# A change to a kernel

A Trainium2 kernel in Tile. Each change is traced through the code before it is run; then its result is given, and at the end why.

## The inputs

From the reference program:

~~~python
D_MODEL = 1024
BATCH = 1
SEQ = 1024
DEPTH = 1
DEC_BATCH = 1
DEC_SEQ = 64
PAST_LEN = 512
CHUNK = 64
Q_BLOCK = 128
NORM_EPS = 1e-6
SSM_D_INNER = 2 * D_MODEL
SSM_HEAD_DIM = 64
SSM_HEADS = SSM_D_INNER // SSM_HEAD_DIM
SSM_GROUPS = 4
SSM_HEADS_PER_GROUP = SSM_HEADS // SSM_GROUPS
SSM_D_STATE = 128
SSM_CONV = 4
SSM_CONV_DIM = SSM_D_INNER + 2 * SSM_GROUPS * SSM_D_STATE
DT_MIN = 1e-3
DT_MAX = 1e-1
ATT_HEADS = 8
ATT_HEAD_DIM = 64
ATT_QK_WIDTH = 2 * ATT_HEADS * ATT_HEAD_DIM
ATT_V_WIDTH = ATT_HEADS * 2 * ATT_HEAD_DIM
ROPE_THETA = 500000.0
ROT_DIM = ATT_HEAD_DIM // 4
D_FF = 2816
FFN_CONV = 3
IN_SIZES = (SSM_D_INNER, SSM_CONV_DIM, SSM_HEADS, ATT_QK_WIDTH, ATT_QK_WIDTH, ATT_V_WIDTH, D_MODEL, D_MODEL)
IN_WIDTH = sum(IN_SIZES)
kernel_name = "hybrid_ssd_diffattn_convffn_stream_step"
~~~

The reference program's inputs, by name, type and shape:

~~~text
x_prompt: float32 [1, 1024, 1024]
x_sample: float32 [1, 64, 1024]
cache_k: float32 [1, 1, 512, 16, 64]
cache_v: float32 [1, 1, 512, 8, 128]
state_ssm: float32 [1, 1, 32, 64, 128]
state_ssm_conv: float32 [1, 1, 3, 3072]
state_ffn_conv: float32 [1, 1, 2, 2816]
norm_mix_w: float32 [1, 1024]
w_in: float32 [1, 1024, 10272]
ssm_conv_w: float32 [1, 4, 3072]
ssm_conv_b: float32 [1, 3072]
ssm_dt_bias: float32 [1, 32]
ssm_a_log: float32 [1, 32]
ssm_d: float32 [1, 32]
ssm_norm_w: float32 [1, 2048]
q_norm_w: float32 [1, 64]
k_norm_w: float32 [1, 64]
lambda_q1: float32 [1, 64]
lambda_k1: float32 [1, 64]
lambda_q2: float32 [1, 64]
lambda_k2: float32 [1, 64]
subln_w: float32 [1, 128]
w_branch_ssm: float32 [1, 2048, 1024]
w_branch_attn: float32 [1, 1024, 1024]
w_out: float32 [1, 1024, 1024]
norm_ffn_w: float32 [1, 1024]
w_up: float32 [1, 1024, 5632]
ffn_conv_w: float32 [1, 3, 2816]
ffn_conv_b: float32 [1, 2816]
w_down: float32 [1, 2816, 1024]
~~~

## The kernel

This version passes the check below. Parts that the changes do not touch are left out, as marked.

~~~python
# ... lines 1 to 6 stand in the diff
from concourse._compat import with_exitstack
F32 = mybir.dt.float32
R32 = mybir.dt.float32r
AF = mybir.ActivationFunctionType
ALU = mybir.AluOpType
AX = mybir.AxisListType
PSUM = bass.MemoryType.PSUM
DRAM = bass.MemoryType.DRAM
P = 128
D = 1024
KT = D // P
TP, TS = 1024, 64
T = TP + TS
PAST = 512
WIDE = ((0, 384), (384, 384), (768, 320))
# ... lines 22 to 25 left out
FT = DFF // P
NORM = (128, 256, 192, 192, 192, 128)
LN_EXP = "natural_log_exp_and_others"
DOWN = (8, 6, 8)
QW = T // 4
ROWS = dict(fa=8, fb=8, fu=4, fs=2, fp=3, fh=2)
PARTS = ("b11", "t2", "b21", "t3", "t1", "t4", "b22")
FPADW = 2 + TP + 2 + TS
# ... lines 34 to 40 stand in the diff
QR = 10
QSQ = 1
NXR = 4
NSQ = 3
QUICK = 400
AT = 4
AHEAD_IN = 100
AHEAD = 100
# ... lines 49 to 64 stand in the diff
N_PRM = 836
@with_exitstack
def hybrid_layer(ctx: ExitStack, tc: tile.TileContext, xT, prm, cst, rope, wvd, win, wbs, wba, wout, wup, wdn,
                 ckT, cv, st0, yT, kT, v, ssm, conv, ffn):
    nc = tc.nc
    V, S, G, PE = nc.vector, nc.scalar, nc.gpsimd, nc.tensor
    act = S.activation
    load = nc.sync.dma_start
    dram = ctx.enter_context(tc.tile_pool(name="dram", bufs=1, space=DRAM))
    cp = ctx.enter_context(tc.tile_pool(name="cp", bufs=1))
# ... lines 75 to 80 stand in the diff
    x_sc = scratch("x_sc", [3 * D, T])
    o_sc, y_sc = scratch("o_sc", [2 * D, T]), scratch("y_sc", [2 * D, T])
    z_sc, g_sc = scratch("z_sc", [2 * D, T]), scratch("g_sc", [2 * D, T])
    a_sc = scratch("a_sc", [32, T])
    x1_sc, x2_sc, x3_sc = (scratch(n, [D, T]) for n in ("x1_sc", "x2_sc", "x3_sc"))
    h_sc = scratch("h_sc", [DFF, T])
    par = cp.tile([P, N_PRM], F32, name="par")
    con = cp.tile([P, 4 * P], F32, name="con")
    ident, ones, tri, blk = (con[:, i * P : (i + 1) * P] for i in range(4))
    eps_t = cp.tile([P, 1], F32, name="eps_t")
    V.memset(eps_t, EPS)
    def col(o):
        return par[:, o : o + 1]
    pm = ctx.enter_context(tc.tile_pool(name="pm", bufs=2, space=PSUM))
    more, at_bank = (None, 0), 0
    def acc(w):
        nonlocal at_bank
        pool, n = more
        at_bank = (at_bank + 1) % (n + 2)
        pool, tag = (pool, "mx") if at_bank < n else (pm, "mm")
        t = pool.tile([P, 512], F32, name=tag, tag=tag)
        return t[:, :w]
    wp = tc.alloc_tile_pool(name="wp", bufs=1, side="right")
    xn_pool = tc.alloc_tile_pool(name="xn", bufs=1, side="right")
    xn = [xn_pool.tile([P, KT, T], R32, name=f"xn_{u}") for u in ("hi", "lo")]
    bx = None
    def rows_by_part(name):
        return [[bx.tile([P, KT, w], R32, name=f"{name}_{u}{x}", tag=f"{u}{x}") for u in ("hi", "lo")]
                for x, (c, w) in enumerate(WIDE)]
    extra, turn, ahead, quick = None, 0, AHEAD_IN, QUICK
    def weights(block, k, m, pool=None):
        nonlocal turn
# ... lines 113 to 121 stand in the diff
            S.copy(hi, w)
            V.tensor_tensor(out=lo, in0=w, in1=hi, op=ALU.subtract)
        return hi, lo
    def product(ps, terms):
        n = len(terms)
        for i, (a_hi, a_lo, b_hi, b_lo) in enumerate(terms):
            PE.matmul(ps, a_hi, b_hi, start=i == 0, stop=False)
            PE.matmul(ps, a_hi, b_lo, start=False, stop=False)
            PE.matmul(ps, a_lo, b_hi, start=False, stop=i == n - 1)
    def project(block, evac):
        w_hi, w_lo = weights(block, KT, P)
        for c, w in WIDE:
            ps = acc(w)
            product(ps, [(w_hi[:, k], w_lo[:, k], *(t[:, k, c : c + w] for t in xn)) for k in range(KT)])
            with tc.high_priority(quick or ahead):
                evac(ps, c, w)
            yield
    def branch(stage, side, src, wts, gates, adds, out):
        parts = rows_by_part("b")
        for (c, w), (hi, lo) in zip(WIDE, parts):
# ... lines 142 to 150 left out
        for ms in TURNS:
            wt = [weights(wts[m], KT, P) for m in ms]
            for (c, w), (hi, lo) in zip(WIDE, parts):
                for m, (w_hi, w_lo) in zip(ms, wt):
# ... lines 155 to 159 left out
                    to = beside[0] if beside else side()[:, :w]
# ... lines 161 to 176 left out
    def run(gen):
        for _ in gen:
            pass
    def rstd_of(pool, out, mean, w, tag, scale=1.0, top=384, t=None):
        t = t or [pool.tile([P, top], F32, name=f"{tag}{i}", tag=f"{tag}{i}") for i in range(2)]
        u, r = (x[: out.shape[0], :w] for x in t)
        act(u, mean, AF.Ln, bias=eps_t[: out.shape[0]], scale=scale)
        act(r, u, AF.Exp, scale=-0.5)
        act(u, r, AF.Square, scale=math.sqrt(0.5 * scale))
# ... lines 186 to 194 stand in the diff
    more = s1.enter_context(tc.tile_pool(name="psx", bufs=3, space=PSUM)), 3
# ... lines 196 to 204 stand in the diff
        for x, w in enumerate(NORM):
            xc = nx.tile([P, KT, max(NORM)], F32, name="xc", tag="xc", bufs=3)
            ps = stat(w)
            for k in range(KT):
                load(out=xc[:, k, :w], in_=xT[:, k, c : c + w])
                if x == 0 and k == 3:
# ... lines 211 to 215 left out
            for k in range(KT):
                sq = nx.tile([P, max(NORM)], F32, name="nsq", tag="nsq", bufs=NSQ)
# ... lines 218 to 222 left out
            rs = nx.tile([P, max(NORM)], F32, name="nrs", tag="nrs", bufs=2)
# ... lines 224 to 231 left out
    def staged(name):
        return st.tile([P, 384], F32, name=name, tag="zr", bufs=ZR)
    def values(f, dt=None, pools=(None, None), out=staged):
        m = 256 if dt is None else 272
        w2 = [weights(win[B_V + 2 * f - 4 + u] if dt is None else wvd[2 * f + u], 4, m, pools[u]) for u in range(2)]
        for i in range(9):
            n = min(P, T - i * P)
            ps = acc(m)[:n]
            hi, lo = (t[:, :, P * i : P * i + n] for t in xn)
            product(ps, [(hi[:, k], lo[:, k],
                          w2[k // 4][0][:, k % 4], w2[k // 4][1][:, k % 4]) for k in range(KT)])
            vo = out("vo")[:, :256]
            with tc.high_priority(quick or ahead):
                S.copy(vo[:n], ps[:, :256])
                if dt is not None:
                    V.tensor_tensor(out=dt[:n, i, 16 * f : 16 * f + 16], in0=ps[:, 256:],
                                    in1=par[:n, O_DTB + 16 * f : O_DTB + 16 * f + 16], op=ALU.add)
# ... lines 249 to 318 stand in the diff
            u = dtw
            act(e, u, AF.Abs)
            act(e, e, AF.Exp, scale=-1.0)
            V.tensor_scalar_add(t, e, 2.0)
            V.reciprocal(t, t)
            V.tensor_tensor(out=t, in0=t, in1=e, op=ALU.mult)
            V.tensor_tensor(out=t2, in0=t, in1=t, op=ALU.mult)
# ... lines 326 to 336 left out
            pa = stat(288)
            PE.matmul(pa, tri, flat(da), start=True, stop=True)
            V.tensor_scalar(flat(nacum), pa, -1.0, None, ALU.mult)
            pl = stat(288)
            PE.matmul(pl, ones, flat(da), start=True, stop=True)
            act(flat(decs), pl, AF.Exp)
# ... lines 343 to 349 stand in the diff
                    n = min(P, T - i * P)
                    PE.matmul(pf[:32, i * P - c : i * P - c + n], da[:n, i], tri[:n, :n], start=True, stop=True)
# ... lines 352 to 366 stand in the diff
        return [t[:, half(kh), QW * q : QW * (q + 1)] for t in xn]
    def split(hi, lo, src):
        S.copy(hi, src)
# ... lines 370 to 387 stand in the diff
        yield own(s2)
        yield own(q12)
        G.tensor_tensor(out=q21, in0=q11, in1=q21, op=ALU.subtract)
        yield own(q21)
        t = [wp.tile([P, WMAX], R32, name=n, tag=n, bufs=2) for n in ("w_hi", "w_lo")]
        for i, src in enumerate((s1, q22)):
            hi, lo = (x[:, 512 * i : 512 * i + 512] for x in t)
            split(hi, lo, src)
            yield hi, lo
        G.tensor_tensor(out=s2, in0=q12, in1=s2, op=ALU.subtract)
# ... lines 398 to 450 stand in the diff
            self.t = {}
            self.u1, self.u2 = (couple(mrow("fu", n)) for n in ("u1", "u2"))
        def at(self, r, h):
            if (r, h) not in self.t:
# ... lines 455 to 460 stand in the diff
        def take(self, r, h, s, ps, u):
            t = self.at(r, h)[:, QW * s : QW * (s + 1)]
            if u is None:
                act(t, ps, AF.Silu)
            else:
                V.tensor_tensor(out=t, in0=ps, in1=u[:, s], op=ALU.add)
            if s == 1:
                t = self.at(r, h)[:, : 2 * QW]
                if u is not None:
                    act(t, t, AF.Silu)
                load(out=z_sc[P * self.f[r] : P * (self.f[r] + 1), 2 * QW * h : 2 * QW * (h + 1)], in_=t)
    class Conv(Rows):
        def made(self, r, h):
            t = self.t[r, h]
            if h == 0:
                G.memset(t[:, 0:3], 0.0)
            else:
                o = O_CS + 3 * self.f[r]
                G.tensor_copy(t[:, 483:486], par[:, o : o + 3])
        def take(self, r, h, s, ps, u):
            t = self.at(r, h)
            for o, d, n in ((0, 3 + QW * s, QW),) if (h, s) != (1, 1) else ((0, 3 + QW, 208), (208, 486, 64)):
                if u is None:
                    S.copy(t[:, d : d + n], ps[:, o : o + n])
                else:
                    V.tensor_tensor(out=t[:, d : d + n], in0=ps[:, o : o + n], in1=u[:, s, o : o + n], op=ALU.add)
            if s == 1:
                if h == 0:
                    G.tensor_copy(self.at(r, 1)[:, 0:3], t[:, 544:547])
                    self.convolve(r, 0)
                    if r == 1:
                        self.convolve(r, 1)
                elif r == 0:
                    self.convolve(r, 1)
        def convolve(self, r, h):
            f, t, n = self.f[r], self.at(r, h), 544 + 3 * h
            if h == 1:
                G.tensor_copy(conv_o[:, f, 0:3], t[:, 480:483])
                G.tensor_copy(conv_o[:, f, 3:6], t[:, 547:550])
            cc = mrow("cc", "cc")[:, :n]
            cw = lambda i: col(O_CW + 4 * f + i)
            act(cc, t[:, :n], AF.Identity, bias=col(O_CB + f), scale=cw(0))
            for i in range(1, 4):
                V.scalar_tensor_tensor(cc, t[:, i : i + n], cw(i), cc, ALU.mult, ALU.add)
# ... lines 505 to 512 stand in the diff
            if start:
                banks[key, s] = acc(QW)
            ps, w, b = banks[key, s], left[p], X[PARTS[p], s]
            for k in range(4):
                c = slice(P * k, P * (k + 1))
                for i, (x, y) in enumerate(((0, 0), (0, 1), (1, 0))):
                    PE.matmul(ps, w[x][:, c], b[y][:, k], start=start and k == i == 0, stop=k == 3 and i == 2,
                              skip_group_check=not start)
            return ps
        at = yield
        for _ in range(14):
            p, s = at
            if p == 0:
                S.copy(u1[:, s], pile("a", p, s, True))
            elif p == 1:
                V.tensor_tensor(out=u2[:, s], in0=pile("b", p, s, True), in1=u1[:, s], op=ALU.add)
            elif p == 2:
                to.take(0, 0, s, pile("a", p, s, False), None)
            elif p == 3:
                V.tensor_tensor(out=u1[:, s], in0=pile("b", p, s, False), in1=u1[:, s], op=ALU.add)
            elif p == 4:
                to.take(1, 1, s, pile("c", p, s, True), u1)
            elif p == 5:
                to.take(1, 0, s, pile("d", p, s, True), u1)
            else:
# ... lines 538 to 565 stand in the diff
        for j in tiles:
            def evac(ps, c, w):
                gt = staged("gt")[:, :w]
                act(gt, ps, AF.Tanh, scale=0.5)
# ... lines 570 to 580 stand in the diff
          tc.tile_pool(name="psc", bufs=1, space=PSUM) as psc, tc.tile_pool(name="psa", bufs=1, space=PSUM) as pa):
        def head_tiles(h):
            def fetch(name, n, b, parts):
                t = ak.tile([P, n], R32, name=name, tag=name, bufs=b)
                for lo, src in parts:
                    load(out=t[lo : lo + src.shape[0]].bitcast(F32), in_=src)
                return t
            by_head = lambda d: [d.rearrange("(x h) t -> h x t", h=16)[2 * h + c] for c in range(2)]
            q, k, ck = by_head(q_st), by_head(k_st), by_head(c_st)
# ... lines 590 to 600 left out
        def attend(h, i, tiles, o_t, ssq, s0):
# ... lines 602 to 606 left out
            both = None
            sc = []
            for c in range(2):
                if nk <= 512:
                    if both is None:
                        both = psc.tile([P, 1024], F32, name="sc", tag="sc", bufs=2)
# ... lines 613 to 616 left out
                for a in range(0, nk, 512):
                    b = min(512, nk - a)
                    if i < 8:
                        r_hi, r_lo = kh_t[c][:, a : a + b], kl_t[c][:, a : a + b]
                    elif a == 0:
                        r_hi, r_lo = ch_t[c], cl_t[c]
                    else:
# ... lines 624 to 630 stand in the diff
                    V.tensor_reduce(out=mx[:n, c : c + 1], in_=ps[:n, :nk], axis=AX.X, op=ALU.max, negate=True)
            if both is not None:
                b3 = both.rearrange("p (c k) -> p c k", c=2)
                V.memset(b3[0:64, :, nk - 64 : nk], NEG)
                V.tensor_reduce(out=mx[:n], in_=b3[:n, :, :nk], axis=AX.X, op=ALU.max, negate=True)
            pr = []
            for c in range(2):
                p_t = at.tile([P, 1024], F32, name="p_t", tag="p_t", bufs=4)
                dst = s0[:n, i : i + 1] if c == 0 else sm[:n, 0:1]
                act(p_t[:n, :nk], sc[c][:n, :nk], AF.Exp, bias=mx[:n, c : c + 1], accum_out=dst)
                pr.append(p_t)
# ... lines 642 to 648 stand in the diff
                pt = pa.tile([P, 512], F32, name="pt", tag="pt", bufs=2)
                a4 = at.tile([P, 512], F32, name="a_t", tag="a_t", bufs=AT)
                a_t.append(a4)
                full = 0
                for b in range(b0, min(nb, b0 + 4)):
                    kw = min(P, nk - b * P)
                    PE.transpose(pt[:kw, (b - b0) * P : (b - b0) * P + n], pr[1][:n, b * P : b * P + kw], ident[:n, :n])
# ... lines 656 to 677 left out
        def head_out(h, o_t, ssq, s0):
            ms, rs, t0, t1 = (at.tile([P, 9], F32, name=n, tag=n, bufs=2) for n in ("ms", "ors", "on0", "on1"))
# ... lines 680 to 688 left out
            for b0 in range(0, 9, 4):
                pt = pa.tile([P, 512], F32, name="pt2", tag="pt", bufs=2)
                top = min(9, b0 + 4)
# ... lines 692 to 701 left out
        tiles = head_tiles(0)
# ... lines 703 to 712 left out
        V.tensor_tensor(out=nlam, in0=lam[:, 1:2], in1=lam[:, 0:1], op=ALU.subtract)
        V.tensor_scalar_add(nlam, nlam, -LAMBDA_INIT)
        late = []
        for h in range(8):
            if h:
                tiles = head_tiles(h)
            o_t = at.tile([P, 9, P], F32, name="o_t", tag="o_t", bufs=2)
            ssq = at.tile([P, 9], F32, name="ssq", tag="ssq", bufs=2)
            s0 = at.tile([P, 9], F32, name="s0", tag="s0", bufs=2)
            V.memset(ssq, 1.0)
            V.memset(s0, 1.0)
# ... lines 724 to 743 stand in the diff
            four = slice(4 * P * g, 4 * P * (g + 1))
            for u in range(2):
                load(out=t[:, u, :w], in_=x_sc[P * (16 + 4 * u + g) : P * (17 + 4 * u + g), c : c + w])
            for d, src in ((t[:, 2:, :w], x_sc), (z, z_sc)):
                load(out=d, in_=src[four, c : c + w].rearrange("(j p) t -> p j t", p=P))
            return t[:, 0:2], t[:, 2:6], z
        def front(g, ch, o, bx, xs):
            L = P if ch < 8 else TS
            c0, cs = P * ch, slice(o, o + L)
            h8 = slice(8 * g, 8 * g + 8)
# ... lines 754 to 760 left out
            for j in range(4):
                PE.transpose(tr[:L, P * j : P * (j + 1)], xs[:, j, cs], ident)
            cb = psi.tile([P, 512], F32, name="cb", tag="cb")
            PE.transpose(cb[:L, 0:P], bx[:, 0, cs], ident)
            PE.matmul(cb[:L, P : P + L], bx[:, 0, cs], bx[:, 1, cs], start=True, stop=True)
            b_cb = sp.tile([P, 2 * P], F32, name="b_cb", tag="b_cb", bufs=3)
            S.copy(b_cb[:L, : P + L], cb[:L, : P + L])
# ... lines 768 to 774 stand in the diff
            V.tensor_tensor(out=bc[:L, :, :L], in0=bc[:L, :, :L], in1=b_cb[:L, P : P + L].unsqueeze(1).to_broadcast([L, 8, L]), op=ALU.mult)
            return L, cs, bc, e2, b_cb, xdt, xw
        def back(g, ch, bx, y, state, start, L, cs, bc, e2, b_cb, xdt, xw):
            h8 = slice(8 * g, 8 * g + 8)
            yi = psi.tile([P, 4, P], F32, name="yi", tag="yi")
# ... lines 780 to 811 left out
        def normed(g, c, w, xs, zt, y):
            rows = slice(4 * P * g, 4 * P * (g + 1))
            part = lambda d: d[rows, c : c + w].rearrange("(j p) t -> p j t", p=P)
            ps = psi.tile([P, 512], F32, name="gst", tag="cb")[:, :w]
            PE.matmul(ps, ones, zt[:, 0], start=True, stop=True)
            rs = sp.tile([P, 384], F32, name="grs", tag="grs", bufs=2)[:, :w]
# ... lines 818 to 825 left out
        def scan():
# ... lines 827 to 829 left out
            def begin(i, g, c, w, o):
                return front(g, (c + o) // P, o, *got[i][:2])
            coming = begin(*steps[0])
            for n, (i, g, c, w, o) in enumerate(steps):
                now, coming = coming, begin(*steps[n + 1]) if n + 1 < len(steps) else None
# ... lines 835 to 859 left out
        def side():
            return bs.tile([P, 384], F32, name="b_g", tag="b_r", bufs=BR)
        def branch_tiles():
# ... lines 863 to 866 left out
            bs = tc.alloc_tile_pool(name="bs", bufs=1, side="right")
# ... lines 868 to 871 left out
        bs, filler = None, chain(filler, branch_tiles())
        for i in scan():
            fill(SCAN_STEPS)
        load(out=conv, in_=conv_o)
# ... lines 876 to 879 left out
    def unit(pool, tag):
# ... lines 881 to 893 left out
    rows = tc.alloc_tile_pool(name="rw", bufs=1)
# ... lines 895 to 900 left out
    def row(tag, name, dt=F32):
        return rows.tile([P, 2 * QW + 4 * (tag in ("fb", "fp"))], dt, name=name, tag=tag, bufs=ROWS[tag])
    def couple(t):
        return t[:, : 2 * QW].rearrange("p (a t) -> p a t", a=2)
    def split(hi, lo, src):
        S.copy(hi, src)
        V.tensor_tensor(out=lo, in0=src, in1=hi, op=ALU.subtract)
    x1 = [[] for _ in range(4)]
# ... lines 909 to 911 left out
    def output(m, quarters):
        if quarters[0] != 3:
            kept[m] = weights(wout[m], KT, P)
        w_hi, w_lo = kept[m]
        for q in quarters:
            cs = slice(QW * q, QW * (q + 1))
# ... lines 918 to 929 left out
            else:
                sq = row("fh", "sq")[:, :QW]
                act(sq, x, AF.Square)
                G.tensor_tensor(out=sums[q], in0=sums[q], in1=sq, op=ALU.add)
    def norm(q):
        ps = psf.tile([P, 512], F32, name="st2", tag="st2")[:, :QW]
        PE.matmul(ps, ones, sums[q], start=True, stop=True)
        t = [row("fu", "n2") for _ in range(2)]
        rs = t[1][:, :QW]
# ... lines 939 to 943 left out
    def part(name, s, src):
        hi, lo = B[name, s] = [unit(*at) for at in home[name, s]]
        for j in range(2):
            js = slice(2 * j, 2 * j + 2)
            split(hi[:, js], lo[:, js], src[j])
    def differences(s, eng):
        b11, b21, b12, b22 = x1[s][:2], x1[s][2:], x1[2 + s][:2], x1[2 + s][2:]
        t2 = [couple(row("fs", "t2")) for _ in range(2)]
        for j in range(2):
            eng.tensor_tensor(out=b11[j], in0=b12[j], in1=b11[j], op=ALU.subtract)
        for j in range(2):
            V.tensor_tensor(out=t2[j], in0=b22[j], in1=b11[j], op=ALU.subtract)
        part("t2", s, t2)
        for j in range(2):
            G.tensor_tensor(out=b12[j], in0=b22[j], in1=b12[j], op=ALU.subtract)
        part("t1", s, b11)
        part("t3", s, b12)
        for j in range(2):
            V.tensor_tensor(out=b21[j], in0=b21[j], in1=t2[j], op=ALU.subtract)
        part("t4", s, b21)
        part("b22", s, b22)
    def left_parts(f):
        a = []
        for r in range(2):
            w = wp.tile([P, WMAX], F32, name="w_f", tag="w_f", bufs=2)
# ... lines 969 to 971 left out
        s1, s2 = (row("fs", n)[:, :512] for n in ("ws1", "ws2"))
        G.tensor_tensor(out=s1, in0=q21, in1=q22, op=ALU.add)
        G.tensor_tensor(out=s2, in0=s1, in1=q11, op=ALU.subtract)
# ... lines 975 to 981 left out
        G.tensor_tensor(out=q21, in0=q11, in1=q21, op=ALU.subtract)
        yield own(q21)
        t = [wp.tile([P, WMAX], R32, name=n, tag=n, bufs=2) for n in ("w_hi", "w_lo")]
        for i, src in enumerate((s1, q22)):
# ... lines 986 to 988 left out
        G.tensor_tensor(out=s2, in0=q12, in1=s2, op=ALU.subtract)
        hi, lo = (wp.tile([P, WMAX], R32, name=n, tag=n, bufs=2)[:, :512] for n in ("w_hi", "w_lo"))
# ... lines 991 to 1007 left out
    left = {0: list(left_parts(0))}
    coming = left_parts(1)
# ... lines 1010 to 1016 left out
        hi, lo = (unit(*at) for at in home[name, s])
# ... lines 1018 to 1052 left out
        at = yield
        for _ in range(14):
# ... lines 1055 to 1092 left out
    early = [(p, s) for p in (0, 2) for s in range(2)]
    rest = [[(p, s) for s in range(2) for p in (1, 3, 4, 5, 6)], [(p, s) for p in (1, 3, 4, 5, 6) for s in range(2)]]
    for at in early:
# ... lines 1096 to 1098 left out
    for _ in range(2):
        more_left(1)
    for at in early:
        pairs[1].send(at)
    for i, at in enumerate(rest[0]):
# ... lines 1104 to 1108 left out
        coming = left_parts(f + 1) if f + 1 < FT else iter(())
# ... lines 1110 to 1119 left out
    load(out=ffn, in_=ffn_o)
# ... lines 1121 to 1157 left out
    win = np.concatenate([blocks(by_dim(q)), blocks(by_dim(k)), vb, blocks(z), blocks(xbc), blocks(gs), blocks(ga)])
# ... lines 1159 to 1184 left out
    rope = np.stack([tab(np.cos), tab(np.sin)], 1)
# ... lines 1186 to 1199 left out
    yT, kT, v, ssm, conv, ffn = got
# ... lines 1201 to 1204 left out
    st = ssm.reshape(2, P, 32, 64).transpose(0, 2, 3, 1)
# ... lines 1206 to 1210 left out
def kernel(**inputs):
# ... lines 1212 to 1218 left out
    for name, a in pack(inputs).items():
        arrays[f"in_{name}_dram"] = a
        args.append(nc.dram_tensor(f"in_{name}_dram", a.shape, _mybir.dt.from_np(a.dtype), kind="ExternalInput").ap())
    for i, (shape, dtype) in enumerate(_OUTS):
        dt = _mybir.dt.from_np(_np.dtype(dtype))
        args.append(nc.dram_tensor(f"out_{i}_dram", shape, dt, kind="ExternalOutput").ap())
# ... lines 1225 to 1228 left out
~~~

## The check

Each version is built for the chip and then run in the instruction-level simulator with its race detector on. The run must end, and the outputs must be finite and agree with the reference within bounds. A version can fail by a data race, a semaphore race, a deadlock, NaN or inf, wrong values, a read of memory that it has not written, or a refusal by the build. The simulator fills memory that was never written with NaN and refuses most reads of bytes that still belong to an earlier tile. Tile gives a tile its slot at its first write; tiles of one tag take their slots in the order in which the code first writes them, while other ready work may be reordered; a deadlock over slots is found when the kernel is built.

## Change 1, to the kernel above

~~~diff
--- before.py
+++ after.py
@@ -1,6 +1,6 @@
 import math
 from itertools import chain
-from contextlib import ExitStack
+from contextlib import ExitStack, nullcontext
 import concourse.bass as bass
 import concourse.tile as tile
 from concourse import mybir
@@ -34,7 +34,8 @@
 FCONVW = FPADW - 2
 CONV_TILES = 24
 B_Q, B_K, B_V, B_Z, B_X, B_G = 0, 8, 16, 20, 36, 60
-WMAX = 4 * (256 + 16)
+WMAX = 1024
+WDT = 4 * (256 + 16)
 ATT_ORDER = (7, 0, 6, 1, 5, 2, 8, 4, 3)
 BR = 11
 TURNS = ((0, 1), (2,), (3,), (4,), (5,), (6, 7))
@@ -49,16 +50,22 @@
 ZR = 3
 LAST = 200
 GATES_AHEAD = 6
-ATT_STEPS = 0.53
-SCAN_STEPS = 1.08
-MID = dict(fa=8, fs=2, fu=4, pr=6, cc=4)
+ATT_STEPS = 0.48
+SCAN_STEPS = 1.12
+LEFT = dict(fa=8, fs=2)
+MID = dict(fu=4, pr=6, cc=4, ss=2, fr=2)
 MIDW = 552
+HALF = T // 2
 def group(g):
     return 16 + g, 20 + g, *range(4 * g, 4 * g + 4)
 CONV = [f for g in range(4) for f in group(g)]
-PAIRS = [p for i in range(4) for p in (("c", CONV[6 * i], CONV[6 * i + 1]), ("z", 4 * i, 4 * i + 1),
-                                       ("c", CONV[6 * i + 2], CONV[6 * i + 3]),
-                                       ("c", CONV[6 * i + 4], CONV[6 * i + 5]), ("z", 4 * i + 2, 4 * i + 3))]
+SEVENS = "qcqzqcq" + "zczc" + "kckckck" + "zczczc" + "cczz"
+def sevens():
+    at = dict(q=0, k=0, z=0, c=0)
+    for kind in SEVENS:
+        i = at[kind]
+        at[kind] += 2
+        yield (kind, CONV[i], CONV[i + 1]) if kind == "c" else (kind, i, i + 1)
 O_MIX, O_FFN, O_CW, O_CB, O_SN, O_D = 0, 8, 16, 112, 136, 152
 O_QN, O_KN, O_FW, O_FB, O_CS = 168, 176, 184, 250, 272
 O_FS, O_DTB, O_AL, O_SUB, O_LAM = 344, 388, 420, 452, 580
@@ -75,6 +82,9 @@
     def scratch(name, shape, dt=F32):
         return dram.tile(shape, dt, name=name, tag=name)
     b_sc = scratch("b_sc", [2 * P, 4 * T // 2])
+    t_sc = scratch("t_sc", [2 * P, 4 * T // 2])
+    r_sc = {n: scratch(f"r_{n}", [D, T]) for n in "qk"}
+    d_sc = scratch("d_sc", [P, 4 * 288])
     q_st, k_st = (scratch(n, [2 * D, T]) for n in ("q_st", "k_st"))
     c_st = scratch("c_st", [2 * D, PAST])
     m_sc, n_sc = scratch("m_sc", [D, T]), scratch("n_sc", [D, T])
@@ -113,9 +123,10 @@
         if pool is None:
             turn = (turn + 1) % 3
         p, b = (pool, 1) if pool is not None else (extra, 1) if extra is not None and turn == 0 else (wp, 2)
-        w = p.tile([P, WMAX], F32, name="w_f", tag="w_f", bufs=b)
-        hi = p.tile([P, WMAX], R32, name="w_hi", tag="w_hi", bufs=b)
-        lo = p.tile([P, WMAX], R32, name="w_lo", tag="w_lo", bufs=b)
+        top = WMAX if p is wp else WDT
+        w = p.tile([P, top], F32, name="w_f", tag="w_f", bufs=b)
+        hi = p.tile([P, top], R32, name="w_hi", tag="w_hi", bufs=b)
+        lo = p.tile([P, top], R32, name="w_lo", tag="w_lo", bufs=b)
         w, hi, lo = (t[:, : k * m].rearrange("p (k m) -> p k m", k=k) for t in (w, hi, lo))
         with tc.high_priority(ahead):
             load(out=w, in_=block.rearrange("p (k m) -> p k m", k=k))
@@ -186,9 +197,6 @@
         V.scalar_tensor_tensor(u, mean, EPS / scale, u, ALU.add, ALU.mult)
         V.scalar_tensor_tensor(out, u, -1.5, r, ALU.add, ALU.mult)
     dq = tc.alloc_tile_pool(name="dq", bufs=1)
-    nacum, decs = (dq.tile([P, 9, 32], F32, name=n) for n in ("nacum", "decs"))
-    dtt = dq.tile([P, 2, 9, 32], F32, name="dtt")
-    dt_tok, dtw = dtt[:, 0], dtt[:, 1]
     conv_o = dq.tile([P, CONV_TILES, 6], F32, name="conv_o")
     s1 = ExitStack()
     ps1 = s1.enter_context(tc.tile_pool(name="ps1", bufs=1, space=PSUM))
@@ -196,9 +204,12 @@
     def stat(w):
         t = ps1.tile([P, 512], F32, name="st", tag="st", bufs=3)
         return t[:, :w]
+    extra = tc.alloc_tile_pool(name="wx1", bufs=1, side="right")
     st = tc.alloc_tile_pool(name="st", bufs=1, side="right")
-    extra = tc.alloc_tile_pool(name="wx1", bufs=1, side="right")
-    first = tc.alloc_tile_pool(name="wx0", bufs=1, side="right")
+    dp = tc.alloc_tile_pool(name="dp", bufs=1, side="right")
+    dts = dp.tile([P, 4, 9, 32], F32, name="dts")
+    nacum, decs, dt_tok, dtw = (dts[:, i] for i in range(4))
+    first = [tc.alloc_tile_pool(name=f"wx0{i}", bufs=1, side="right") for i in range(3)]
     with tc.tile_pool(name="nx", bufs=1) as nx:
         S.preload_act_table_set(LN_EXP)
         c = 0
@@ -249,70 +260,16 @@
             load(out=v[P * i : P * i + n, 256 * f : 256 * (f + 1)], in_=vo[:n])
             yield
     V.memset(dtw[TS:, 8], 0.0)
-    two = [values(0, dtw), values(1, dtw, (extra, first))]
+    two = [values(0, dtw, (extra, first[0])), values(1, dtw, first[1:])]
     for _ in range(9):
         for u in two:
             next(u)
     quick = None
-    first.release()
+    for p in first[::-1]:
+        p.release()
+    tu = tc.alloc_tile_pool(name="tu", bufs=1)
+    tt = tc.alloc_tile_pool(name="tt", bufs=1)
     with tc.tile_pool(name="qk", bufs=1) as qk:
-        rp = qk.tile([P, 2, T], F32, name="rp")
-        load(out=rp, in_=rope)
-        wq8 = qk.tile([P, 8], F32, name="wq8")
-        V.tensor_scalar_mul(wq8, par[:, O_QN : O_QN + 8], 0.125)
-        def row(name, w=T):
-            t = qk.tile([P, T], F32, name=name, tag="qr", bufs=QR)
-            return t[:, :w]
-        def split_out(src, j, n, to):
-            hi = qk.tile([P, T], R32, name="qh", tag="qh", bufs=2)[:, :n]
-            lo = qk.tile([P, T], R32, name="ql", tag="ql", bufs=2)[:, :n]
-            S.copy(hi, src)
-            V.tensor_tensor(out=lo, in0=src, in1=hi, op=ALU.subtract)
-            for u, t in enumerate((hi, lo)):
-                load(out=to[D * u + P * j : D * u + P * (j + 1), :], in_=t.bitcast(F32))
-        def heads(blk0, wcol, to, plain):
-            ss = row("ss")
-            rows = [row("qr") for _ in range(KT)]
-            def block(j):
-                r = rows[j]
-                def evac(ps, c, w):
-                    S.copy(r[:, c : c + w], ps)
-                    if j == 0:
-                        act(ss[:, c : c + w], ps, AF.Square)
-                    else:
-                        sq = qk.tile([P, 384], F32, name="qsq", tag="qsq", bufs=QSQ)
-                        act(sq[:, :w], ps, AF.Square)
-                        V.tensor_tensor(out=ss[:, c : c + w], in0=ss[:, c : c + w], in1=sq[:, :w], op=ALU.add)
-                return project(win[blk0 + j], evac)
-            tiles = [block(j) for j in range(KT)]
-            run(chain(*tiles))
-            rs = qk.tile([P, T], F32, name="qrs", tag="qrs")
-            for c, w in WIDE:
-                ps = stat(w)
-                PE.matmul(ps, blk, ss[:, c : c + w], start=True, stop=True)
-                rstd_of(qk, rs[:, c : c + w], ps, w, "qn", 1.0 / 64)
-            def finish(j):
-                if plain is not None:
-                    load(out=plain[P * j : P * (j + 1), :], in_=rows[j])
-                split_out(rows[j], j, T, to)
-            for j in range(2, KT):
-                V.scalar_tensor_tensor(rows[j], rows[j], wcol(j), rs, ALU.mult, ALU.mult)
-                finish(j)
-            for j in range(2):
-                V.scalar_tensor_tensor(rows[j], rows[j], wcol(j), rs, ALU.mult, ALU.mult)
-            for c in (0, T // 2):
-                cs = slice(c, c + T // 2)
-                t1 = qk.tile([P, T // 2], F32, name="t1", tag="t1")
-                t2 = qk.tile([P, T // 2], F32, name="t2", tag="t2")
-                x1, x2, co, si = rows[0][:, cs], rows[1][:, cs], rp[:, 0, cs], rp[:, 1, cs]
-                V.tensor_tensor(out=t1, in0=x2, in1=si, op=ALU.mult)
-                V.tensor_tensor(out=t2, in0=x1, in1=si, op=ALU.mult)
-                V.tensor_tensor(out=x1, in0=x1, in1=co, op=ALU.mult)
-                V.tensor_tensor(out=x1, in0=x1, in1=t1, op=ALU.subtract)
-                V.tensor_tensor(out=x2, in0=x2, in1=co, op=ALU.mult)
-                V.tensor_tensor(out=x2, in0=x2, in1=t2, op=ALU.add)
-            for j in range(2):
-                finish(j)
         def steps():
             small = lambda n: qk.tile([P, 9, 32], F32, name=n, tag=n)
             da, e, t, t2 = (small(n) for n in ("da", "de", "dt", "dt2"))
@@ -343,7 +300,7 @@
             V.tensor_tensor(out=flat(dtw), in0=pl, in1=flat(nacum), op=ALU.add)
             act(dtw, dtw, AF.Exp)
             V.tensor_tensor(out=dtw, in0=dtw, in1=dt_tok, op=ALU.mult)
-            af = row("af")[:32]
+            af = qk.tile([P, T], F32, name="af")[:32]
             for c, w in WIDE:
                 pf = stat(512)
                 for i in range(c // P, -(-(c + w) // P)):
@@ -352,15 +309,8 @@
                 V.tensor_copy(af[:, c : c + w], pf[:32, :w])
             load(out=a_sc, in_=af)
         steps()
-        heads(B_Q, lambda j: wq8[:, j : j + 1], q_st, None)
-        for j in range(KT):
-            ck = row("ck", PAST)
-            load(out=ck, in_=ckT[P * j : P * (j + 1), :])
-            split_out(ck, j, PAST, c_st)
-        heads(B_K, lambda j: col(O_KN + j), k_st, kT)
-    extra.release()
-    extra = None
-    st.release()
+        load(out=d_sc, in_=dts.rearrange("p a b c -> p (a b c)"))
+    dp.release()
     def half(h):
         return slice(0, 4) if h == 0 else slice(4, 8)
     def quarter(kh, q):
@@ -370,18 +320,74 @@
         V.tensor_tensor(out=lo, in0=src, in1=hi, op=ALU.subtract)
     def couple(t):
         return t[:, : 2 * QW].rearrange("p (a t) -> p a t", a=2)
-    def left_blocks(b0, b1, row):
+    X = {}
+    for s in range(2):
+        X["b11", s], X["b21", s], X["b22", s], X["t1", s] = quarter(0, s), quarter(1, s), quarter(1, 2 + s), quarter(0, 2 + s)
+        for n in ("t2", "t3", "t4"):
+            X[n, s] = [tu.tile([P, 4, QW], R32, name=f"{n}{s}{u}") for u in range(2)]
+    def differences(s, j):
+        js = slice(2 * j, 2 * j + 2)
+        def trow(name, dt=F32):
+            return couple(tt.tile([P, 2 * QW], dt, name=name, tag=name, bufs=1 + (name == "f11")))
+        def whole(name, kh, q, eng):
+            t = trow(name)
+            hi, lo = (x[:, js].bitcast(F32) for x in quarter(kh, q))
+            eng.tensor_tensor(out=t, in0=hi, in1=lo, op=ALU.add)
+            return t
+        def part(n, src):
+            hi, lo = X[n, s]
+            split(hi[:, js], lo[:, js], src)
+        f12, f11 = whole("f12", 0, 2 + s, V), whole("f11", 0, s, G)
+        V.tensor_tensor(out=f11, in0=f12, in1=f11, op=ALU.subtract)
+        f22 = whole("f22", 1, 2 + s, V)
+        t2 = trow("t2f")
+        V.tensor_tensor(out=t2, in0=f22, in1=f11, op=ALU.subtract)
+        part("t2", t2)
+        G.tensor_tensor(out=f12, in0=f22, in1=f12, op=ALU.subtract)
+        part("t3", f12)
+        f21 = whole("f21", 1, s, G)
+        V.tensor_tensor(out=f21, in0=f21, in1=t2, op=ALU.subtract)
+        part("t4", f21)
+        hi, lo = trow("t1h", R32), trow("t1l", R32)
+        split(hi, lo, f11)
+        for u, t in enumerate((hi, lo)):
+            o = HALF * 2 * j + QW * s
+            d = t_sc[P * u : P * (u + 1), HALF * 2 * j : HALF * (2 * j + 2)].rearrange("p (a t) -> p a t", a=2)
+            load(out=d[:, :, QW * s : QW * (s + 1)], in_=t.bitcast(F32))
+    for s in range(2):
+        for j in range(2):
+            differences(s, j)
+    for u in range(2):
+        load(out=b_sc[P * u : P * (u + 1), :].rearrange("p (a t) -> p a t", a=4), in_=xn[u][:, :4, HALF:].bitcast(F32))
+    for f in (2, 3):
+        run(values(f))
+    tt.release()
+    s1.close()
+    st.release()
+    extra.release()
+    extra = None
+    lp = tc.alloc_tile_pool(name="lp", bufs=1)
+    mid = tc.alloc_tile_pool(name="mid", bufs=1, side="right")
+    def fourth(src):
+        for u in range(2):
+            load(out=xn[u][:, :4, HALF:].bitcast(F32), in_=src[P * u : P * (u + 1), :].rearrange("p (a t) -> p a t", a=4))
+    fourth(t_sc)
+    def mrow(tag, name, dt=F32):
+        return mid.tile([P, MIDW], dt, name=name, tag=tag, bufs=MID[tag])
+    def left_blocks(b0, b1):
+        def row(tag, name, dt=F32):
+            return lp.tile([P, 512], dt, name=name, tag=tag, bufs=LEFT[tag])
         a = []
         for b in (b0, b1):
             w = wp.tile([P, WMAX], F32, name="w_f", tag="w_f", bufs=2)
-            load(out=w[:, :1024], in_=b)
-            a += [w[:, :512], w[:, 512:1024]]
+            load(out=w, in_=b)
+            a += [w[:, :512], w[:, 512:]]
         q11, q12, q21, q22 = a
-        s1, s2 = (row("fs", n)[:, :512] for n in ("ws1", "ws2"))
+        s1, s2 = (row("fs", n) for n in ("ws1", "ws2"))
         G.tensor_tensor(out=s1, in0=q21, in1=q22, op=ALU.add)
         G.tensor_tensor(out=s2, in0=s1, in1=q11, op=ALU.subtract)
         def own(src):
-            hi, lo = (row("fa", n, R32)[:, :512] for n in ("wh", "wl"))
+            hi, lo = (row("fa", n, R32) for n in ("wh", "wl"))
             split(hi, lo, src)
             return hi, lo
         yield own(q11)
@@ -398,53 +404,63 @@
         hi, lo = (wp.tile([P, WMAX], R32, name=n, tag=n, bufs=2)[:, :512] for n in ("w_hi", "w_lo"))
         split(hi, lo, s2)
         yield hi, lo
-    tu = tc.alloc_tile_pool(name="tu", bufs=1)
-    mid = tc.alloc_tile_pool(name="mid", bufs=1)
-    def mrow(tag, name, dt=F32):
-        return mid.tile([P, MIDW], dt, name=name, tag=tag, bufs=MID[tag])
-    X = {}
-    for s in range(2):
-        X["b11", s], X["b21", s], X["b22", s], X["t1", s] = quarter(0, s), quarter(1, s), quarter(1, 2 + s), quarter(0, 2 + s)
-        for n in ("t2", "t3", "t4"):
-            X[n, s] = [tu.tile([P, 4, QW], R32, name=f"{n}{s}{u}") for u in range(2)]
-    for u in range(2):
-        for k in range(4):
-            load(out=b_sc[P * u : P * (u + 1), T // 2 * k : T // 2 * (k + 1)], in_=xn[u][:, k, T // 2 :].bitcast(F32))
-    def differences(s, j, late):
-        js = slice(2 * j, 2 * j + 2)
-        def whole(tag, kh, q, eng):
-            t = couple(mrow(tag, "xf"))
-            hi, lo = (x[:, js].bitcast(F32) for x in quarter(kh, q))
-            eng.tensor_tensor(out=t, in0=hi, in1=lo, op=ALU.add)
-            return t
-        def part(n, src):
-            hi, lo = X[n, s]
-            split(hi[:, js], lo[:, js], src)
-        f12, f11 = whole("pr", 0, 2 + s, V), whole("fa", 0, s, G)
-        V.tensor_tensor(out=f11, in0=f12, in1=f11, op=ALU.subtract)
-        f22 = whole("pr", 1, 2 + s, V)
-        t2 = couple(mrow("cc", "t2"))
-        V.tensor_tensor(out=t2, in0=f22, in1=f11, op=ALU.subtract)
-        part("t2", t2)
-        G.tensor_tensor(out=f12, in0=f22, in1=f12, op=ALU.subtract)
-        part("t3", f12)
-        f21 = whole("cc", 1, s, G)
-        V.tensor_tensor(out=f21, in0=f21, in1=t2, op=ALU.subtract)
-        part("t4", f21)
-        late.append((f11, s, js))
-    late = []
-    for s in range(2):
-        for j in range(2):
-            differences(s, j, late)
-    for f in (2, 3):
-        run(values(f, out=lambda n: mrow("fu", n)))
-    for src, s, js in late:
-        hi, lo = X["t1", s]
-        split(hi[:, js], lo[:, js], src)
-    s1.close()
     psb = ExitStack()
     more = psb.enter_context(tc.tile_pool(name="psb", bufs=6, space=PSUM)), 6
     ahead = AHEAD
+    wq8 = dq.tile([P, 8], F32, name="wq8")
+    V.tensor_scalar_mul(wq8, par[:, O_QN : O_QN + 8], 0.125)
+    class Heads:
+        def __init__(self, kind):
+            self.kind, self.n, self.ss = kind, 0, {}
+            self.to, self.plain = (q_st, None) if kind == "q" else (k_st, kT)
+        def wcol(self, j):
+            return wq8[:, j : j + 1] if self.kind == "q" else col(O_KN + j)
+        def keep(self, j, h, t):
+            load(out=r_sc[self.kind][P * j : P * (j + 1), HALF * h : HALF * (h + 1)], in_=t)
+        def squares(self, h, t):
+            if h not in self.ss:
+                self.ss[h] = mrow("ss", "ss")[:, :HALF]
+                act(self.ss[h], t, AF.Square)
+            else:
+                sq = mrow("cc", "sq")[:, :HALF]
+                act(sq, t, AF.Square)
+                G.tensor_tensor(out=self.ss[h], in0=self.ss[h], in1=sq, op=ALU.add)
+        def rotated(self, h, x1, x2):
+            co, si, t1, t2 = (mrow("cc", n)[:, :HALF] for n in ("co", "si", "t1", "t2"))
+            for i, t in enumerate((co, si)):
+                load(out=t, in_=rope[:, i, HALF * h : HALF * (h + 1)])
+            for i, x in enumerate((x1, x2)):
+                act(x, x, AF.Copy, scale=self.wcol(i))
+            V.tensor_tensor(out=t1, in0=x2, in1=si, op=ALU.mult)
+            V.tensor_tensor(out=t2, in0=x1, in1=si, op=ALU.mult)
+            V.tensor_tensor(out=x1, in0=x1, in1=co, op=ALU.mult)
+            V.tensor_tensor(out=x1, in0=x1, in1=t1, op=ALU.subtract)
+            V.tensor_tensor(out=x2, in0=x2, in1=co, op=ALU.mult)
+            V.tensor_tensor(out=x2, in0=x2, in1=t2, op=ALU.add)
+            for i, x in enumerate((x1, x2)):
+                self.keep(i, h, x)
+        def finish(self):
+            for h in range(2):
+                for s in range(2):
+                    at = self.ss[h][:, QW * s : QW * (s + 1)]
+                    ps = acc(QW)
+                    PE.matmul(ps, blk, at, start=True, stop=True)
+                    rstd_of(mid, at, ps, QW, "qn", 1.0 / 64, t=[mrow("cc", "qn") for _ in range(2)])
+            for h in range(2):
+                for j in range(KT):
+                    x = mrow("fr", "raw")[:, :HALF]
+                    load(out=x, in_=r_sc[self.kind][P * j : P * (j + 1), HALF * h : HALF * (h + 1)])
+                    if j < 2:
+                        V.tensor_tensor(out=x, in0=x, in1=self.ss[h], op=ALU.mult)
+                    else:
+                        V.scalar_tensor_tensor(x, x, self.wcol(j), self.ss[h], ALU.mult, ALU.mult)
+                    if self.plain is not None:
+                        load(out=self.plain[P * j : P * (j + 1), HALF * h : HALF * (h + 1)], in_=x)
+                    hi, lo = (mrow("cc", n, R32)[:, :HALF] for n in ("qh", "ql"))
+                    split(hi, lo, x)
+                    for u, t in enumerate((hi, lo)):
+                        load(out=self.to[D * u + P * j : D * u + P * (j + 1), HALF * h : HALF * (h + 1)], in_=t.bitcast(F32))
+                    yield
     class Rows:
         def __init__(self, f, g):
             self.f = (f, g)
@@ -455,6 +471,25 @@
                 self.t[r, h] = mrow("pr", "pre")
                 self.made(r, h)
             return self.t[r, h]
+    class Headed(Rows):
+        def __init__(self, f, g, of):
+            super().__init__(f, g)
+            self.of = of
+        def made(self, r, h):
+            pass
+        def take(self, r, h, s, ps, u):
+            t = self.at(r, h)[:, QW * s : QW * (s + 1)]
+            if u is None:
+                S.copy(t, ps)
+            else:
+                V.tensor_tensor(out=t, in0=ps, in1=u[:, s], op=ALU.add)
+            if s == 1:
+                t = self.at(r, h)[:, :HALF]
+                self.of.squares(h, t)
+                if self.f[0] > 0:
+                    self.of.keep(self.f[r], h, t)
+                elif (1 - r, h) in self.t:
+                    self.of.rotated(h, *(self.at(i, h)[:, :HALF] for i in range(2)))
     class Gated(Rows):
         def made(self, r, h):
             pass
@@ -505,8 +540,7 @@
             act(cc, cc, AF.Silu)
             for o, d, w in ((0, 0, 544),) if h == 0 else ((0, 544, 480), (483, TP, 64)):
                 load(out=x_sc[P * f : P * (f + 1), d : d + w], in_=cc[:, o : o + w])
-    def seven(kind, f, g, left):
-        to = (Conv if kind == "c" else Gated)(f, g)
+    def seven(to, left):
         u1, u2 = to.u1, to.u2
         banks = {}
         def pile(key, p, s, start):
@@ -538,28 +572,33 @@
                 to.take(0, 1, s, pile("c", p, s, False), u2)
             at = yield
     def blocks_of(kind, f, g):
-        b = B_X if kind == "c" else B_Z
-        return left_blocks(win[b + f], win[b + g], mrow)
+        b = dict(q=B_Q, k=B_K, z=B_Z, c=B_X)[kind]
+        return left_blocks(win[b + f], win[b + g])
+    heads = {n: Heads(n) for n in "qk"}
     both = [(p, s) for p in range(7) for s in range(2)]
-    early, rest = [(p, s) for p in (0, 2) for s in range(2)], [(p, s) for p in (1, 3, 4, 5, 6) for s in range(2)]
-    left = list(blocks_of(*PAIRS[0]))
-    for n, at in enumerate(PAIRS):
-        coming = blocks_of(*PAIRS[n + 1]) if n + 1 < len(PAIRS) else iter(())
+    begin = [(p, s) for p in (0, 2, 1, 3, 5, 4, 6) for s in range(2)]
+    order = list(sevens())
+    left, finishing = list(blocks_of(*order[0])), iter(())
+    for n, (kind, f, g) in enumerate(order):
+        coming = blocks_of(*order[n + 1]) if n + 1 < len(order) else iter(())
         nxt = []
-        u = seven(*at, left)
+        u = seven(Conv(f, g) if kind == "c" else Gated(f, g) if kind == "z" else Headed(f, g, heads[kind]), left)
         next(u)
-        for p, s in (early + rest if n == 0 else both):
+        for p, s in begin if n == 0 else both:
             u.send((p, s))
             if s == 1:
                 nxt += [x for x in [next(coming, None)] if x is not None]
-            if n + 1 == len(PAIRS) and (p, s) == (4, 1):
-                for x in range(2):
-                    for k in range(4):
-                        load(out=xn[x][:, k, T // 2 :].bitcast(F32), in_=b_sc[P * x : P * (x + 1), T // 2 * k : T // 2 * (k + 1)])
+                next(finishing, None)
+            if n + 1 == len(order) and (p, s) == (4, 1):
+                fourth(b_sc)
         left = nxt + list(coming)
+        if kind in heads and f == 6:
+            finishing = heads[kind].finish()
+    assert next(finishing, None) is None
     psb.close()
     more = None, 0
     mid.release()
+    lp.release()
     tu.release()
     st = tc.alloc_tile_pool(name="st", bufs=1, side="right")
     def gate_tiles(tiles):
@@ -570,11 +609,12 @@
                 load(out=g_sc[P * j : P * (j + 1), c : c + w], in_=gt)
             yield from project(win[B_G + j], evac)
     filler, spare = gate_tiles(range(15, -1, -1)), 0.0
-    def fill(rate):
+    def fill(rate, behind=None):
         nonlocal spare
         spare += rate
         while spare >= 1:
-            next(filler, None)
+            with tc.issue_after(behind) if behind is not None else nullcontext():
+                next(filler, None)
             spare -= 1
     fill(GATES_AHEAD)
     with (tc.tile_pool(name="ak", bufs=1) as ak, tc.tile_pool(name="at", bufs=1) as at,
@@ -624,7 +664,7 @@
                         r_hi, r_lo = kh_t[c][:, TP:T], kl_t[c][:, TP:T]
                     lhs = q_t[c][:, P * i : P * i + n]
                     PE.matmul(ps[:n, a : a + b], lhs, r_hi, start=True, stop=False)
-                    PE.matmul(ps[:n, a : a + b], lhs, r_lo, start=False, stop=True)
+                    at_pe = PE.matmul(ps[:n, a : a + b], lhs, r_lo, start=False, stop=True).ins
                 if both is None:
                     if i < 8:
                         V.memset(ps[0:64, nk - 64 : nk], NEG)
@@ -642,7 +682,7 @@
             V.reciprocal(sm[:n, 1:2], sm[:n, 0:1])
             V.scalar_tensor_tensor(sm[:n, 1:2], sm[:n, 1:2], nlam[:n], s0[:n, i : i + 1], ALU.mult, ALU.mult)
             V.scalar_tensor_tensor(pr[1][:n, :nk], pr[1][:n, :nk], sm[:n, 1:2], pr[0][:n, :nk], ALU.mult, ALU.add)
-            yield
+            yield at_pe
             a_t = []
             nb = -(-nk // P)
             for b0 in range(0, nb, 4):
@@ -724,20 +764,23 @@
             last = None
             for x, i in enumerate(ATT_ORDER):
                 unit = attend(h, i, tiles, o_t, ssq, s0)
-                next(unit)
+                behind = next(unit)
                 if last is not None:
                     run(last)
                 last = unit
                 for f in late:
                     f()
                 late = []
-                fill(ATT_STEPS)
+                fill(ATT_STEPS, behind)
             run(last)
             late = [lambda h=h, o=o_t, q=ssq, s=s0: head_out(h, o, q, s)]
         late[0]()
     with (tc.tile_pool(name="sin", bufs=1) as sin, tc.tile_pool(name="sp", bufs=1) as sp,
           tc.tile_pool(name="psi", bufs=1, space=PSUM) as psi, tc.tile_pool(name="pss", bufs=1, space=PSUM) as pss):
         more = psi, 1
+        dts = sp.tile([P, 4, 9, 32], F32, name="dts")
+        nacum, decs = (dts[:, i] for i in range(2))
+        load(out=dts, in_=d_sc.rearrange("p (a b c) -> p a b c", a=4, b=9))
         def fetch(g, c, w):
             t = sin.tile([P, 6, 384], F32, name="in", tag="in", bufs=2)
             z = sin.tile([P, 4, 384], F32, name="zin", tag="zin", bufs=2)[:, :, :w]
@@ -768,7 +811,7 @@
             xx = sp.tile([P, 2, 8, 64], F32, name="xx", tag="xx", bufs=2)
             xdt, xw = xx[:, 0], xx[:, 1]
             tr3 = tr[:L].rearrange("p (e q) -> p e q", e=8).unsqueeze(1).to_broadcast([L, 2, 8, 64])
-            V.tensor_tensor(out=xx[:L], in0=tr3, in1=dtt[:L, :, ch, h8].unsqueeze(3).to_broadcast([L, 2, 8, 64]), op=ALU.mult)
+            V.tensor_tensor(out=xx[:L], in0=tr3, in1=dts[:L, 2:, ch, h8].unsqueeze(3).to_broadcast([L, 2, 8, 64]), op=ALU.mult)
             G.affine_select(bc[:L, :, :L], bc[:L, :, :L], [[0, 8], [1, L]], ALU.is_ge, -1e30, base=0, channel_multiplier=-1)
             for e in range(8):
                 act(bc[:L, e, :L], bc[:L, e, :L], AF.Exp, bias=nacum[:L, ch, 8 * g + e : 8 * g + e + 1])
~~~

### Trace

1. Hunks in order.
   - Imports: `nullcontext` is added.
   - Constants: `WMAX` becomes 1024, with `WDT` = 1088. `LEFT` and `MID` set new tag counts, `HALF` = 544, and `SEVENS`/`sevens()` replace `PAIRS`.
   - DRAM: `t_sc`, `r_sc`, `d_sc` are added.
   - `weights`: the width depends on the pool.
   - Pools: `dp` holds `dts`; `extra` now lies under `st`; `first` is three pools.
   - The `qk` block: `rp`, `wq8`, `row`, `split_out`, `heads` and the `ckT` loop go. `af` is its own tile and `dts` is stored to `d_sc`.
   - `differences` moves earlier, with `tt` tiles and `t1` going to `t_sc`. `lp` and `mid` are new, and `fourth` reloads a quarter of `xn`.
   - `Heads` and `Headed`: the q and k projections go through seven-product blocks, with `finish` interleaved.
   - `fill` takes `behind`. The scan reloads `dts`.

2. Weight widths. `values(0, dtw, (extra, first[0]))` and `values(1, dtw, first[1:])` need 4*272 = 1088 columns. Neither pool is `wp`, so `top` is `WDT`. In `wp`, `project` needs 8*128 = 1024 and `values(2)`, `values(3)` need 4*256 = 1024. Both fit.

3. Are the pools released in stack order? The right side holds wp, xn, extra, st, dp, first0, first1, first2. The releases run `first[::-1]`, `dp`, `st`, `extra`, and `mid` follows. On the left, `tu` then `tt`; `qk` opens and closes above them, `tt` is released, `lp` comes next, and the end releases `lp`, then `tu`. Nested correctly on both sides.

4. `dts`. Index 0 is nacum, 1 decs, 2 dt_tok, 3 dtw. The store comes after `steps()` has written all four, and `V.memset(dtw[TS:, 8], 0.0)` covers the short last chunk. `d_sc` is 4*288 = 1152 wide, and 4*9*32 = 1152. The scan takes `dts[:L, 2:, ch, h8]`, the same pair as the old `dtt`. Names rebound in the same function scope reach `front`.

5. `t1` through DRAM. For j = 0, `d` spans columns 0 to 1087 as two runs of 544, and s = 0, 1 fill 0:272 and 272:544 of each. For j = 1 it spans 1088 to 2175. `fourth(t_sc)` reads four runs of 544 into `xn[u][:, :4, HALF:]`, which are the columns of `quarter(0, 2 + s)`. Before that, `b_sc` saves the originals, and `values(2)` and `values(3)` read `xn` earlier in the code, so the tracked write-after-read edges hold `fourth` back. At the last pair `fourth(b_sc)` follows (4, 1), after the final use of `t1`. Every byte of `t_sc` is written.

6. Order of blocks. `SEVENS` has 7+4+7+6+4 = 28 letters: 4 q, 4 k, 8 z, 12 c, which covers 8, 8, 16 and 24 tiles. The first is q, so the changed order `begin` meets `Headed` only. The `Conv` rule that (1, 1) precedes (1, 0) is therefore not touched. In `begin`, 5 comes before 4; `u1` is final after p = 3, so both read the right sum. `rotated(0)` fires at p = 5, s = 1, with (0, 0) present; `rotated(1)` fires at p = 6, with (1, 1) present.

7. Can slots lock in `begin`? After p = 2 the next pair's second `own` asks for two `fa` slots and can take those of left[2], while left[1] is still to be read by p = 1. The matmuls of p = 1 need nothing from the next pair, so they go ahead and free the slots of left[1]. The same holds for `w_hi` after p = 5 with p = 4 pending. No circle.

8. `finish`. The first `next` takes four `acc` banks while a0, a1 are open. At that point at most six banks of eight are held, and each statistic bank is freed after `rstd_of`. Sixteen yields and the end need 17 calls; the four pairs after the last q give 28, so the `ss` slots (2) are done with before k starts. The four tiles of `rotated` fit `cc=4`, and no earlier `cc` tile waits for them.

9. Values of q and k. `rotated` applies the weight and rotates before the rstd, which is one factor per head through `blk` and is applied later by `x * self.ss[h]`. Squares are taken before the in-place rotation. `finish` multiplies rows j < 2 by rstd only, others by weight and rstd. Legality of `act(x, x, AF.Copy, scale=...)` with a per-partition scale: the Trainium skill's ScalarE page states that scale may be an immediate or a `[128,1]` pointer, though its page on the ScalarE activation tables notes Copy has its own operand handling. This stays a small residue.

10. For removed blocks, who writes each scratch now? `q_st` and `k_st` come from `self.to[...]` in `finish`; `kT` from `self.plain`. `a_sc` still has `load(out=a_sc, in_=af)`. For `c_st`, the old writer was:
   `load(out=ck, in_=ckT[P * j : P * (j + 1), :])`
   `split_out(ck, j, PAST, c_st)`
   Both lines are deleted, as is `split_out` itself. No added line names `c_st` or `ckT`. `Heads.__init__` picks only `(q_st, None)` or `(k_st, kT)`.

11. Is `c_st` still read? `head_tiles` keeps `q, k, ck = by_head(q_st), by_head(k_st), by_head(c_st)`, untouched by the diff. In `attend`, for i = 8 and a = 0, `r_hi, r_lo = ch_t[c], cl_t[c]` feeds the score matmul over the 512 past keys. The lines fetching `ch_t` from `ck` are left out, but their names and the 512 width leave no other source. A second writer in left-out text would have duplicated the old loop; none is visible. So `c_st`, 2048 x 512 floats, is a scratch tile with no writer.

12. What happens first? At head 0, `head_tiles(0)` loads from DRAM bytes the kernel never wrote. If that read were let through, they would carry NaN into the decode scores and then `yT`. The read itself comes before any output.

13. `fill(ATT_STEPS, behind)`. `at_pe` is the last score matmul, yielded before the transposes. The added edges are to an earlier PE instruction, so they point backward only.

14. Ranking. The missing writer of `c_st` is certain on every schedule; the `Copy` scale is only a remote doubt. The forecast is a read of never-written memory, with NaN as the alternative label for the same fault.

Verdict before the run: it reads memory that it has not written, or goes out of bounds (chance of passing: 4 in 100).

### Result

The version produced NaN or inf.

~~~text
NonfiniteError: c_st_67 has 32768 nan elements, 100%
~~~

## Trying a fix

Steps 10 to 12 of the trace already name this fault. The message's `c_st_67` is the unwritten scratch, and 32768 equals 64 * 512, likely one 64-row part of a `ck` fetch. The repair must restore the split and stores of `ckT` into `c_st`.

~~~diff
--- before.py
+++ after.py
@@ -410,4 +410,11 @@
     wq8 = dq.tile([P, 8], F32, name="wq8")
     V.tensor_scalar_mul(wq8, par[:, O_QN : O_QN + 8], 0.125)
+    for j in range(KT):
+        ck = mrow("fr", "ck")[:, :PAST]
+        load(out=ck, in_=ckT[P * j : P * (j + 1), :])
+        hi, lo = (mrow("cc", n, R32)[:, :PAST] for n in ("ch", "cl"))
+        split(hi, lo, ck)
+        for u, t in enumerate((hi, lo)):
+            load(out=c_st[D * u + P * j : D * u + P * (j + 1), :], in_=t.bitcast(F32))
     class Heads:
         def __init__(self, kind):
~~~

Eight rounds write both halves of `c_st`, 2 * 8 * 128 = 2048 rows of 512, before `head_tiles(0)` reads them. The tiles reuse `fr` (2 slots) and `cc` (4 slots), and 512 fits `MIDW` 552, so no space is added. Each round uses one `fr` and two `cc` slots, freed by its own split and stores, so no circle arises. The remaining risk is a fault that the NaN stop hid in attention, the scan or the final comparison. Chance of passing: 86 in 100.

The patched version passed the check.

The run confirms that `c_st`, filled before `head_tiles(0)`, was all that this check lacked; the patched version was not run on a chip. The patch cures the fault and adds no ordering edge by hand. It gives up nothing of the change, but its eight rounds come in the code ahead of the first block instead of between blocks. They could also follow the k heads, drawn through `finishing`.

## Why change 1 failed

The rule is the check's own: never-written memory holds NaN, and a scratch tile gets its values only from stores in the kernel. Before the change, the `ckT` loop with `split_out(ck, j, PAST, c_st)` stood between the two `heads` calls and filled `c_st` ahead of attention.

A chip would be harmed too: by the code, the decode attention would use whatever HBM held instead of the cached keys. Not run.

The trace in hindsight. The forecast was right in its cause: steps 10 and 11 decided it by asking who still writes `c_st`. The fault showed as NaN in the data read, which step 14 had named as another label.

Step 12 is false in "The read itself comes before any output": `values` has already issued `load(out=v[...])`, and `finish` has stored `kT` through `self.plain`, both ahead of `head_tiles(0)` in the code. Step 1 is false in calling `mid` new: the deleted lines already allocate a pool `mid`, and the change moves it to the right side. Neither slip touches the cause.

Step 11 rested on left-out fetch lines; the tensor name in the message settles that `c_st` is read unwritten. Step 9's doubt over `AF.Copy` with a per-partition scale is settled by the failing run only as to the build, which accepted the line before the simulator stopped; the patched version keeps that line and passes, so the simulated outputs agree with the reference too, but it was not run on a chip.

To carry over. When a change replaces a block that filled several scratch buffers, list each buffer the old block wrote and find its new writer before the first remaining read; here q, k and `a_sc` had one and the cached keys in `c_st` did not.
